# A change to a kernel

A Trainium2 kernel in raw Bass. Each change is traced through the code before it is run; then its result is given, and at the end why.

## The inputs

From the reference program:

~~~python
D_MODEL = 1024
BATCH = 1
SEQ = 256
DEPTH = 1
GRID_W = 64
CTX_LEN = 256
HEAD_DIM = 64
N_Q_HEADS = 8
N_KV_HEADS = 2
Q_PER_KV = N_Q_HEADS // N_KV_HEADS
ATTN_WIDTH = N_Q_HEADS * HEAD_DIM
KV_WIDTH = N_KV_HEADS * HEAD_DIM
WINDOW = 128
BLOCK = 128
ROPE_BASE = 10000.0
ROPE_PAIRS = HEAD_DIM // 4
CONV_WIDTH = D_MODEL // 2
CONV_K = 3
PEER_HEADS = 8
PEER_KEY_DIM = 256
PEER_N_KEYS = 128
PEER_N_EXPERTS = PEER_N_KEYS * PEER_N_KEYS
PEER_TOPK = 16
PEER_CHUNK = 128
N_MOD = 6
EPS = 1e-6
NEG_INF = -1e30
PROJ_SIZES = (ATTN_WIDTH, KV_WIDTH, KV_WIDTH, CONV_WIDTH, CONV_WIDTH, CONV_WIDTH, D_MODEL, D_MODEL)
PROJ_WIDTH = sum(PROJ_SIZES)
PROJ_SPLITS = tuple(int(s) for s in np.cumsum(PROJ_SIZES)[:-1])
KV_START = ATTN_WIDTH
KV_END = ATTN_WIDTH + 2 * KV_WIDTH
CHUNK = 64
N_META = 16
Q_BLOCK = 128
MLA_HEADS = 8
MLA_Q_RANK = 384
MLA_KV_RANK = 256
MLA_NOPE = 128
MLA_ROPE = 64
MLA_V = 128
ROPE_HALF = MLA_ROPE // 2
ROPE_THETA = 10000.0
GLA_HEADS = 4
GLA_DV = D_MODEL
def setup_inputs(seed=0):
    out = dict(first_inputs(seed))
    for name, value in second_inputs(seed + 1).items():
        if name != "x":
            out[name + "_2"] = value
    return out
def setup_inputs(seed=0):
    import zlib
    import numpy as np
    out = dict(_drawn_inputs(seed))
    spreads = {}
    factors = {'attn_sink': 5.771,
     'mla_q_norm_2': 8.0,
     'mla_kv_norm_2': 7.13,
     'qn_nope_2': 8.0,
     'qn_pe_2': 8.0,
     'kn_nope_2': 8.0,
     'kn_pe_2': 8.0,
     'gla_norm_2': 30.064,
     'gla_b_a_2': 3.889,
     'norm_ffn_2': 8.0}
    for name, (base, spread) in spreads.items():
        noise = np.random.default_rng([zlib.crc32(name.encode()), seed]).standard_normal(out[name].shape)
        drawn = base * np.exp(spread * noise) if base else spread * noise
        out[name] = jnp.asarray(drawn.astype(out[name].dtype))
    for name, factor in factors.items():
        out[name] = (out[name] * factor).astype(out[name].dtype)
    return out
~~~

## The kernel

This version passes the check below. Parts that the changes do not touch are left out, as marked.

~~~python
import math
import numpy as np
import concourse.bass as bass
from concourse import mybir
F32 = mybir.dt.float32
F32R = mybir.dt.float32r
U32 = mybir.dt.uint32
ALU = mybir.AluOpType
ACT = mybir.ActivationFunctionType
AX_X = mybir.AxisListType.X
P = 128
D = 1024
KD = D // P
T = 256
NT = T // P
CTX = 256
META = 16
TM = T + META
EPS = 1e-6
NEG = -1.0e30
HEAD = 64
GROUP = 4
WINDOW = 128
HEADS = 8
# ... lines 25 to 27 left out
LEVELS = 7
RING = 4
UNIT = KD * P
# ... lines 31 to 38 stand in the diff
MOD_ACC = 8
B_STAT = (3, 7)
B_SCORE = (4, 5)
B_PT = 6
# ... lines 43 to 63 left out
    at, n = {}, 0
# ... lines 65 to 80 left out
    ga, gv = w_in[:, 2304:3328], w_in[:, 3328:4352]
# ... lines 82 to 84 left out
    part = lambda i: w2[:, c[i]:c[i + 1]]
# ... lines 86 to 108 left out
    at, n = unit_table()
# ... lines 110 to 121 left out
    at, n = {}, 0
    for key, size in table:
        at[key] = (n, size)
# ... lines 125 to 142 left out
        first = i % (2 * half) < half
# ... lines 144 to 150 left out
        "iota": np.tile(np.arange(P), (P, 1)), "token": np.tile(i[:, None], (1, 64)),
# ... lines 152 to 154 left out
    place = np.where((i % HEAD < 32)[:, None], pos[None, :] // 64, pos[None, :] % 64).astype(f32)
# ... lines 156 to 160 left out
    first = {"rot": rotation(16), "cos": np.cos(angle), "sin": np.sin(angle),
             "mask": mask.transpose(1, 0, 2).reshape(P, -1)}
# ... lines 163 to 184 left out
        self.unit, self.ready, self.pairs, self.rows, self.cols = unit, ready, pairs, rows, cols
        self.engine, self.take = engine, take
        self.start, self.stop = True, True
        self.each = ()
def build(nc, stream, xc, metaT, vectors, common, consts1, consts2, keys1, keys2, w_a2, out):
    units, n_units = unit_table()
    top = [(nc.sbuf_base + 31) // 32 * 8]
    def place(name, shape, dtype=F32, at=None):
        size = math.prod(shape[1:])
        where = top[0] if at is None else at
        t = nc.alloc_sbuf_tensor_at(name, shape, dtype, offset=4 * where)
        if at is None:
            top[0] += (size + 7) // 8 * 8
        return t, where
    ring, _ = place("ring", [P, RING, UNIT])
    resid, _ = place("resid", [P, KD, T])
# ... lines 201 to 206 stand in the diff
    vec_at, n_vec = offsets(VECS)
    con_at, n_con = offsets(CONSTS)
    vec, _ = place("vec", [P, n_vec])
    con, _ = place("con", [P, n_con])
    mod, _ = place("mod", [P, 48, 2])
    scale1, _ = place("scale1", [P, KD, 2])
    scale2, _ = place("scale2", [P, KD])
    small, _ = place("small", [P, 32])
    half_gate, _ = place("half_gate", [P, KD])
# ... lines 216 to 223 stand in the diff
    def v_(name, i=0, n=1):
        a = vec_at[name][0] + i
        return vec[:, a:a + n]
# ... lines 227 to 229 left out
    ident, blk64, iota, ones = c_("ident"), c_("blk64"), c_("iota"), onesbuf[:, :]
# ... lines 231 to 233 left out
        def take(self, *shape):
            n = math.prod(shape)
            a = self.at
            self.at += n
            assert self.at <= self.n, (self.at, self.n)
            ap = self.t[:, a:a + n]
            if len(shape) == 2:
                ap = ap.rearrange("p (a b) -> p a b", a=shape[0])
            if len(shape) == 3:
                ap = ap.rearrange("p (a b c) -> p a b c", a=shape[0], b=shape[1])
            return ap
    gates_dram = {b: nc.dram_tensor(f"gates{b}", (P, P, P), F32, kind="Internal").ap() for b in (1, 2)}
    ps = nc.alloc_psum_tensor("ps", [P, 8, 512], F32)
    sems = {}
    def S(name):
        if name not in sems:
            sems[name] = nc.alloc_semaphore(name)
        return sems[name]
    def wait(eng, name, value):
        if value > 0:
            eng.wait_ge(S(name), value)
# ... lines 255 to 257 left out
    for unit in range(n_units):
# ... lines 259 to 263 left out
    def arrival(unit):
        return ring_full[place_of[unit]], 16 * nth_there[unit]
    def slot(unit):
        p = place_of[unit]
        return ring[:, p, :] if p < RING else s_area[:, (p - RING) * UNIT:(p - RING + 1) * UNIT]
# ... lines 269 to 286 left out
    G1.at = 3 * 2 * HALF
# ... lines 288 to 290 left out
    A2 = Space(arena, P * T)
# ... lines 292 to 297 left out
    hin, n2, sq2 = named("hin", KD, TM), A2.take(KD, TM), A2.take(KD, TM)
    cq_b, cqn, ckv_b, ckvn = named("cq", 3, T), A2.take(3, T), A2.take(2, TM), A2.take(2, TM)
    kpe_raw, kpe_n, kpe_rot = A2.take(TM), A2.take(TM), A2.take(TM)
    qnope, qnope_n = named("qnope", HEADS, T), named("qnope_n", HEADS, T)
    qpe, qpe_rot = named("qpe", 4, T), A2.take(4, T)
# ... lines 303 to 312 left out
    la, lb = G2.take(GLA_HEADS, TM), G2.take(GLA_HEADS, TM)
    silu_g = G2.take(KD, T)
    SA = Space(s_area, NT * HEADS * 2 * P)
# ... lines 316 to 321 stand in the diff
        out = []
        for shape in sizes:
# ... lines 324 to 345 left out
    acts = arena
    K = Space(gbuf, 10240)
# ... lines 348 to 351 left out
    gate_sum = K.take(2, 4)
    K.at = (K.at + 7) // 8 * 8
    picks_pos, _ = place("picks_pos", [P, 64], U32, at=gbuf_at + K.at)
# ... lines 355 to 370 stand in the diff
    def tile(group, unit, ready, pairs, rows, cols, engine, take):
        t = Tile(unit, ready, pairs, rows, cols, engine, take)
        if engine:
            taken[engine] += 1
        t.n, t.seq, t.bank = len(tiles), taken.get(engine, 0), len(tiles) % NPROJ
        tiles.append(t)
        group_of.setdefault(group, []).append(t.n)
    def std_pairs(unit, rhs, k=KD, at=0):
        return [(slot(unit)[:, at + i * P:at + (i + 1) * P], rhs[:, i]) for i in range(k)]
    def take_copy(dst):
        def f(kind, eng, src):
            return eng.copy(dst, src) if kind == "act" else eng.tensor_copy(dst, src)
        return f
    def take_func(dst, func):
        def f(kind, eng, src):
            return eng.activation(dst, src, func)
        return f
    def take_gate(dst):
        def f(kind, eng, src):
            return eng.activation(dst, src, ACT.Tanh, scale=0.5)
        return f
    def take_times(dst, other, scalar=None):
        def f(kind, eng, src):
            if scalar is None:
                return eng.tensor_tensor(dst, src, other, ALU.mult)
            return eng.scalar_tensor_tensor(dst, src, scalar, other, ALU.mult, ALU.mult)
        return f
    MOD_BANKS = (4, 5, 6, 7)
# ... lines 399 to 439 left out
    def v_pairs(u, src, t, n):
        return [(src[:, k, t:t + n], slot(u)[:, k * P:(k + 1) * P]) for k in range(KD)]
# ... lines 442 to 448 left out
        for _ in range((0, 2, 2, 1)[j]):
# ... lines 450 to 463 left out
        def f(kind, eng, src):
            chain(eng.tensor_tensor(z_b[:, i, :], src, gc_b[:, i, :], ALU.mult), eng)
            w = lambda tap: v_("conv_w", tap * 4 + i)
            chain(eng.tensor_scalar(conv_b[:, i, :], z_b[:, i, :], w(1), None, ALU.mult), eng)
            chain(eng.scalar_tensor_tensor(conv_b[:, i, 1:T], z_b[:, i, 0:T - 1], w(0), conv_b[:, i, 1:T],
                                           ALU.mult, ALU.add), eng)
            return eng.scalar_tensor_tensor(conv_b[:, i, 0:T - 1], z_b[:, i, 1:T], w(2), conv_b[:, i, 0:T - 1],
                                            ALU.mult, ALU.add)
# ... lines 472 to 496 left out
        def f(kind, eng, src):
            if n == 0:
                eng.wait_ge(S("taken_act"), sig1_taken)
            return eng.scalar_tensor_tensor(mixed[:, n, :], sga[:, n, :], 1.0, src, ALU.add, ALU.mult)
        return f
    def add_take(dst, gate, tmp):
        def f(kind, eng, src):
            chain(eng.scalar_tensor_tensor(tmp, gate, 1.0, src, ALU.add, ALU.mult), eng)
            return eng.tensor_tensor(dst, dst, tmp, ALU.add)
# ... lines 506 to 523 left out
        def f(kind, eng, src):
            dst = resid[:, n, :]
            if scalar is None:
                return eng.scalar_tensor_tensor(dst, src, 0.5, dst, ALU.mult, ALU.add)
            return eng.scalar_tensor_tensor(dst, src, scalar(n), dst, ALU.mult, ALU.add)
# ... lines 529 to 533 left out
    def group2(key, dst, ready, rhs, n, engine="act", k=KD, per=1, make=take_copy, width=None):
# ... lines 535 to 550 left out
    for i, u in enumerate(units["uq"]):
        for s in range(2):
            m = 2 * i + s
            dst = qnope[:, m, :] if m < HEADS else qpe[:, m - HEADS, :]
# ... lines 555 to 558 left out
    KT2 = [(0, P), (P, P), (T, META)]
    for half, u in enumerate(units["ukv_v"]):
        for t, (a, n) in enumerate(KT2):
# ... lines 562 to 571 stand in the diff
    gates2_taken = taken["act"]
    def wo_mla_take(n):
        def f(kind, eng, src):
            if n == 0:
                eng.wait_ge(S("taken_act"), gates2_taken)
            return eng.scalar_tensor_tensor(mixed2[:, n, :], sgate_a[:, n, :], 1.0, src, ALU.add, ALU.mult)
# ... lines 578 to 598 left out
    def pe_tiles(pe, numbers):
        for n in numbers:
            t = tiles[n]
            pe.wait_ge(S(arrival(t.unit)[0]), arrival(t.unit)[1])
            if t.ready:
                wait(pe, *t.ready)
            before = tiles[n - NPROJ] if n >= NPROJ else t
            if before.engine and n >= NPROJ:
                wait(pe, "taken_" + before.engine, before.seq)
            last = len(t.pairs) - 1
            for i, (lhs, rhs) in enumerate(t.pairs):
                for name in t.each:
                    wait(pe, name, i + 1)
                mm = pe.matmul(ps[0:t.rows, t.bank, 0:t.cols], lhs, rhs, start=(t.start and i == 0),
                               stop=(t.stop and i == last))
            mm.then_inc(S("tile_done"), 1)
    def take_tiles(kind, eng, numbers):
        for n in numbers:
            t = tiles[n]
            for m in weigh_at.get(n, ()):
                weigh_mod(kind, eng, m)
            if t.engine == kind:
                eng.wait_ge(S("tile_done"), n + 1)
                t.take(kind, eng, ps[0:t.rows, t.bank, 0:t.cols]).then_inc(S("taken_" + kind), 1)
# ... lines 623 to 632 stand in the diff
            self.each = each
            self.src = src
# ... lines 635 to 651 left out
        def act(self, eng):
            for r in self.ready:
                wait(eng, *r)
            for k in range(self.steps):
# ... lines 656 to 658 left out
                if self.each:
                    wait(eng, *self.each(k))
                eng.activation(self.squares[:, a, 0:self.cols], self.src[:, a, :], ACT.Square).then_inc(S("norm_squared"), 1)
            for g in range(len(self.groups)):
                eng.wait_ge(S("norm_inverted"), self.g0 + g + 1)
                r = self.root[:, (self.g0 + g) % 2, 0:self.cols]
# ... lines 665 to 670 stand in the diff
            for g, group in enumerate(self.groups):
                wait(eng, "norm_inverted", self.g0 + g - 1)
                bank = B_STAT[(self.g0 + g) % 2]
                for i, k in enumerate(group):
                    if self.each:
                        eng.wait_ge(S("norm_squared"), self.s0 + k + 1)
                    mm = eng.matmul(ps[:, bank, 0:self.cols], self.lhs, self.squares[:, k, 0:self.cols],
                                    start=(i == 0), stop=(i == len(group) - 1))
# ... lines 679 to 684 stand in the diff
                eng.wait_ge(S("norm_summed"), self.g0 + g + 1)
                chain(eng.tensor_scalar(r, ps[:, B_STAT[(self.g0 + g) % 2], 0:self.cols], 1.0 / self.width, EPS,
                                        ALU.mult, ALU.add), eng)
                eng.reciprocal(r, r).then_inc(S("norm_inverted"), 1)
            for r in self.ready:
                wait(eng, *r)
            n = len(self.groups)
            invert(0)
            for g in range(n):
# ... lines 694 to 700 left out
                for k in self.groups[g]:
                    ins = eng.scalar_tensor_tensor(self.dst(k), self.src[:, k, :], self.gain(k), root, ALU.mult, ALU.mult)
                    if self.done_each:
                        ins.then_inc(S(self.done_each), 1)
# ... lines 705 to 735 left out
    def early_hi(act, b, half, table="wq"):
        unit, h = units[f"{table}{b}"][0] + half // 2, halves(b, table) + half
# ... lines 738 to 742 left out
    def early_lo(dve, b, half, table="wq"):
        unit, h = units[f"{table}{b}"][0] + half // 2, halves(b, table) + half
# ... lines 745 to 748 left out
        def f(act, k):
            if k == KD - 2:
                early_hi(act, b, 0)
                early_hi(act, b, 1)
            if k == KD - 1:
                early_hi(act, b, 2)
# ... lines 755 to 757 left out
        def f(dve, root):
            for k in range(KD + ENTER_LAG):
                if k < KD:
                    dve.scalar_tensor_tensor(h_full[:, k, :], resid[:, k, :], gain(k), root, ALU.mult, ALU.mult)\
                       .then_inc(S("peer_in"), 1)
                j = k - ENTER_LAG
                if j < 0:
                    continue
                dve.wait_ge(S("hsplit_hi"), (b - 1) * KD + j + 1)
                hi, lo = hsplit[:, 0, j, :].bitcast(F32), hsplit[:, 1, j, :]
                if b == 1:
                    ins = dve.scalar_tensor_tensor(lo, h_full[:, j, :], mod[:, 24 + j, 0:1], hi, ALU.add, ALU.subtract)
                else:
                    ins = dve.tensor_tensor(lo, h_full[:, j, :], hi, ALU.subtract)
                ins.then_inc(S("hsplit_ready"), 1)
# ... lines 773 to 883 left out
    norm_ckv = Norm(ckv_b, sq2, 2, TM, [[0, 1]], ones, 256, rs2, [("norm_summed", 5)],
                    lambda k: v_("kv_norm", k), dst=lambda k: ckvn[:, k, :], done="ckv_ready")
    kpe3 = kpe_raw.rearrange("p (a t) -> p a t", a=1)
# ... lines 887 to 895 stand in the diff
                    [("o_gla_ready", 4), ("norm_summed", 27)], lambda k: v_("gla_norm", k % 2),
                    dst=lambda k: og_n[:, k, :], done="og_normed")
    ffn_taken = tiles[group_of["w_out"][-1]].seq
    norm_ffn = Norm(resid[:, :, :], sq2, KD, T, [list(range(KD))], ones, D, rs2, [],
                    None, apply=enter_peer(2, lambda k: v_("norm_ffn", k)), before_square=before_square(2),
                    each=lambda k: ("taken_dve", ffn_taken - KD + k + 1))
    rope_count = [0]
    class Rope:
        def __init__(self, items, n, rot, cos, sin, ready, tmp, done, taken=None):
# ... lines 905 to 957 left out
        def __init__(self, items, n_keys, key_tiles, scale, probs, pt, fill, ready, outs, step=None):
# ... lines 959 to 1085 left out
    for h in range(HEADS):
        outs2.append((region(h), attn2[:, h, :]))
        rows = slice((h % 2) * 64, (h % 2) * 64 + 64)
        for t in range(NT):
            q = slice(t * P, (t + 1) * P)
            items2.append(dict(
# ... lines 1092 to 1095 left out
                copy=h if t == NT - 1 else None, wait_out=h - 1))
    att2 = Attention(items2, TM, KT2, 192 ** -0.5, probs2, pt2,
                     pieces([group_of["gate_a"][4:], group_of["gate_b"]], len(items2)),
                     [("kn_ready", 1), ("rope2_ready", 2), ("taken_act", v2_taken)], outs2,
                     step=dict(pe=lambda eng, i: pe_gla_level(eng, i - 1), dve=lambda eng, i: dve_gla_level(eng, i),
                               act=lambda eng, i: act_gla_level(eng, i + 1)))
# ... lines 1102 to 1107 stand in the diff
                pe.wait_ge(S("gla_logit_taken"), 1)
            pe.matmul(ps[:, 4 + h % 3, 0:TM], wa2_b[0:16, h * P:(h + 1) * P], ga_b[0:16, :], start=True,
                      stop=True).then_inc(S("gla_logit"), 1)
    def dve_gla_decay(dve):
        dve.wait_ge(S("taken_act"), ga_taken)
# ... lines 1113 to 1135 left out
        act.activation(lb, lb, ACT.Exp, scale=-1.0).then_inc(S("gla_e"), 1)
        act.wait_ge(S("gla_e"), 1)
        act.activation(lb, lb, ACT.Ln, bias=1.0).then_inc(S("gla_log"), 1)
# ... lines 1139 to 1168 left out
        dist = t * LEVELS + n
# ... lines 1170 to 1183 left out
        src = ps[:, GLA_BANK, :].rearrange("p (h i) -> p h i", h=GLA_HEADS)
# ... lines 1185 to 1187 left out
        ins = dve.tensor_tensor(atmp, src, mask, ALU.mult)
# ... lines 1189 to 1191 left out
    def act_gla_level(act, m):
# ... lines 1193 to 1195 left out
        if n < LEVELS:
# ... lines 1197 to 1199 left out
            act.activation(gd, gd, ACT.Exp, scale=-1.0).then_inc(S("gla_fade"), 1)
    def pe_gla_level(pe, m):
# ... lines 1202 to 1204 left out
        wait(pe, "gla_kept", m)
# ... lines 1206 to 1208 left out
        mm.then_inc(S("gla_pair"), 1)
    def pe_gla_out(pe):
# ... lines 1211 to 1213 left out
        for h in range(GLA_HEADS):
            pe.transpose(ps[0:META, 3, h * P:(h + 1) * P], kdec[0][:, h, :], ident)
        for h in range(GLA_HEADS):
            mm = pe.transpose(ps[:, 6, h * P:(h + 1) * P], kdec[1][:, h, :], ident)
# ... lines 1218 to 1224 stand in the diff
            src = 2 if n == 0 else 0
            for h in range(GLA_HEADS):
                bank = 3 if h < 2 else 7
                mm = pe.matmul(ps[:, bank, (h % 2) * 256:(h % 2 + 1) * 256], kdecT[n][0:rows, h, :],
                               gv[0:rows, src, h * 256:(h + 1) * 256], start=True, stop=True)
            mm.then_inc(S("gla_state"), 1)
# ... lines 1231 to 1233 left out
        for t in range(NT):
            for h in range(GLA_HEADS):
                for e in range(2):
# ... lines 1237 to 1241 left out
                    if x % 4 == 3:
                        mm.then_inc(S("gla_o"), 1)
# ... lines 1244 to 1257 left out
    def act_gla_out(act):
        act.wait_ge(S("gla_turned"), 1)
        act.copy(kdecT[0][0:META, :, :], ps[0:META, 3, :].rearrange("p (h d) -> p h d", h=GLA_HEADS))
        act.copy(kdecT[1], ps[:, 6, :].rearrange("p (h d) -> p h d", h=GLA_HEADS)).then_inc(S("gla_turned_copied"), 1)
# ... lines 1262 to 1273 left out
        return pe.matmul(ps[:, bank, 0:T], w_lo, m_both[:, 0, :], start=False, stop=stop)
    UB = 4
# ... lines 1276 to 1282 stand in the diff
    TAKE_SLOT = 2 * TURN_UNIT + 4
    NQ = 16
    BEFORE = {"wq": 0, "u": NQ, "v": NQ + P}
    PER_BLOCK = NQ + 2 * P
    def halves(b, table):
        return ((b - 1) * PER_BLOCK + BEFORE[table]) * 2
    def banks_freed(b, table):
        return (b - 1) * (NQ + P + 4) + BEFORE[table]
    def peer_pe_scores(pe, b):
        pe.wait_ge(S("u_bank_free"), banks_freed(b, "u") + 4)
        pe.wait_ge(S(f"keys_loaded{b}"), 16)
        for t in range(NT):
            for j in range(16):
                bank = (4 if t == 0 else 0) + j // 4
                mm = pe.matmul(ps[:, bank, (j % 4) * P:(j % 4 + 1) * P],
                               q_area[:, j * T + t * P:j * T + (t + 1) * P], keys_area[:, j, :], start=True, stop=True)
                if j % 4 == 3:
                    mm.then_inc(S("peer_scored"), 1)
    def peer_act_scores(act, b):
        for m in range(8):
            t, n = m // 4, m % 4
# ... lines 1304 to 1310 stand in the diff
            eng.wait_ge(S("u_bank_free"), i * per + (banks_freed(b, table) + s + 1))
        if kind == "act":
            eng.wait_ge(S(arrival(unit)[0]), i * (16 * per // RING) + arrival(unit)[1])
        for half in range(2):
            hslot = (h0 + half) % HLRING
            raw = slot(unit)[:, half * HALF:(half + 1) * HALF]
            if kind == "pe":
                eng.wait_ge(S("split_hi"), i * 2 * per + (h0 + half + 1))
                eng.wait_ge(S("split_lo"), i * 2 * per + (h0 + half + 1))
                for n in range(KD // 2):
# ... lines 1321 to 1325 left out
                    mm = passes(eng, ps[:, s % 4, 0:T], w, m, k == 0, k == KD - 1)
                mm.then_inc(S("split_used"), 1)
            if kind == "act" and 2 * s + half >= ready:
                eng.wait_ge(S("split_used"), i * 2 * per + (h0 + half + HLRING * b - HLRING + 1))
                eng.copy(hl[:, hslot, 0, :], raw).then_inc(S("split_hi"), 1)
            if kind == "dve" and 2 * s + half >= ready:
                eng.wait_ge(S("split_hi"), i * 2 * per + (h0 + half + 1))
                eng.tensor_tensor(hl[:, hslot, 1, :], raw, hl[:, hslot, 0, :].bitcast(F32), ALU.subtract)\
# ... lines 1334 to 1340 stand in the diff
            for s in range(UB):
                u_unit(kind, eng, b, i, s, table=table)
    def load_gelu(act, b):
        act.activation(small[:, 15 + b:16 + b], v_("sink"), ACT.Gelu)
    def take_unit(eng, b, i, s, per=4, table="u"):
        eng.wait_ge(S("split_used"), i * 2 * per + (halves(b, table) + HLRING * b + 2 * s + 2))
        dst, func = (acts, ACT.Gelu) if table == "u" else (q_area, ACT.Copy)
        eng.activation(dst[:, ds(i * (per * T) + s * T, T)], ps[:, s % 4, 0:T], func).then_inc(S("u_bank_free"), 1)
    def topk_part(eng, i, q, n):
        t, h = i // 2, (i % 2) * ITEMS + q
        scores = s_area[:, t * 2048 + h * 256:t * 2048 + (h + 1) * 256]
        at = slice(q * TOPK, q * TOPK + 8)
        at8 = slice(q * TOPK + 8, (q + 1) * TOPK)
        both = [(x, scores[:, x * P:(x + 1) * P], tmpbuf[:, x * P:(x + 1) * P]) for x in range(2)]
# ... lines 1355 to 1375 left out
        if n == 6:
            eng.max(best[:, at], keybuf[:, :])
        if n == 7:
            eng.max_index(picks_pos[:, at], best[:, at], keybuf[:, :])
# ... lines 1380 to 1386 stand in the diff
    def lookup_part(eng, b, i, n):
        best = picks_best[:, i, :].rearrange("p (m k) -> p m k", k=TOPK)
        g4 = gates[:, i, :].rearrange("p (m k) -> p m k", k=TOPK)
        row = slice(i % 2 * 64, i % 2 * 64 + 64)
# ... lines 1391 to 1395 left out
        if n == 1:
            eng.tensor_scalar(rank1, pos_f, 1.0 / TOPK, -15.0 / 32, ALU.mult, ALU.add)
            eng.drain()
# ... lines 1399 to 1440 left out
        late = gates[:, 2:4, :].rearrange("p a b -> p (a b)")
# ... lines 1442 to 1444 left out
    def pool_scatter(pool, b):
# ... lines 1446 to 1448 left out
        for i in range(2):
            pool.wait_ge(S("picks_ready"), 2 * (b - 1) + i + 1)
            for head in range(ITEMS):
                wait(pool, "scattered", 16 * sent)
# ... lines 1453 to 1461 left out
    PER_ZERO = P * P // ZEROS // ZERO_PARTS
    def zero_part(eng, b, n):
# ... lines 1464 to 1520 stand in the diff
        at = s % GATE_RING
        dve.wait_ge(S(f"gates_in{at}"), i * 16 + 16 * ((b - 1) * N_IT + s // GATE_RING + 1))
        c = ds(i * (UB * T) + s * T, P)
        dve.tensor_tensor(acts[:, c], acts[:, c], gring[:, at, :], ALU.mult).then_inc(S("gate_applied"), 1)
    def v_loop(kind, eng, b):
        v_first = units[f"v{b}"][0]
        def last_banks(pe):
            for half in range(2):
                for s in (UB - 2, UB - 1):
                    h = halves(b, "v") + 2 * s + half
                    pe.wait_ge(S("split_hi"), (N_IT - 1) * 2 * UB + h + 1)
                    pe.wait_ge(S("split_lo"), (N_IT - 1) * 2 * UB + h + 1)
                for n in range(KD // 2):
                    for s in (UB - 2, UB - 1):
                        hslot = (halves(b, "v") + 2 * s + half) % HLRING
                        w = [hl[:, hslot, x, n * P:(n + 1) * P] for x in range(2)]
                        mm = wide_passes(pe, half * KD // 2 + n, w[0], w[1], csplit[:, s % CRING, :, :], False, s == UB - 1)
# ... lines 1538 to 1547 stand in the diff
                c = ds(i * (UB * T) + s * T, T)
                if kind == "act":
                    eng.wait_ge(S(arrival(unit)[0]), i * 16 + arrival(unit)[1])
                for half in range(2):
                    hslot = (h0 + half) % HLRING
                    part = slice(half * HALF, (half + 1) * HALF)
                    if kind == "act":
                        eng.wait_ge(S("split_used"), i * 2 * UB + (h0 + half + HLRING * b - HLRING + 1))
# ... lines 1556 to 1571 stand in the diff
                            w = [hl[:, hslot, x, n * P:(n + 1) * P] for x in range(2)]
                            mm = wide_passes(eng, half * KD // 2 + n, w[0], w[1], csplit[:, cslot, :, :],
                                             first and s == 0, False)
# ... lines 1575 to 1584 stand in the diff
        if kind == "pe":
            last_banks(eng)
    def peer_pe(pe, b):
        u_unit("pe", pe, b, 0, 0, first=True, table="wq")
        pe.wait_ge(S("peer_in"), KD * b)
        pe.drain().then_inc(S("split_used"), HLRING - EARLY)
# ... lines 1591 to 1597 left out
        u_loop("pe", pe, b, 1, TURN_UNIT // UB)
        for s in range(TURN_UNIT // UB * UB, P):
# ... lines 1600 to 1613 stand in the diff
        enter_act(act, b)
        for s in range(UB):
# ... lines 1616 to 1621 left out
        take_unit(act, b, NQ // UB, -1, table="wq")
        early_hi(act, b, 3, "u")
# ... lines 1624 to 1641 stand in the diff
            u_unit("dve", dve, b, 0, s, table="wq", ready=EARLY)
        u_loop("dve", dve, b, 1, NQ // UB, table="wq")
        for half in range(HLRING):
            early_lo(dve, b, half, "u")
        dve.wait_ge(S("peer_s_copied"), 8 * b)
        def between(n):
            i, step = divmod(n, ROUND_SLOTS)
            if i < ROUNDS and step < ITEMS * ITEM_SLOTS:
                topk_part(dve, i, *divmod(step, ITEM_SLOTS))
            elif i < ROUNDS:
# ... lines 1652 to 1666 stand in the diff
            src = ps[:, k, part * T:(part + 1) * T]
            if b == 1:
# ... lines 1669 to 1671 left out
        for k in range(KD + 1):
            half, n = divmod(k, KD // 2)
            if k < KD:
                if n < KD // 2 - 1:
                    dve.wait_ge(S("bank_final"), (b - 1) * (KD - 2) + half * (KD // 2 - 1) + n + 1)
                else:
                    dve.wait_ge(S("split_used"), used - 2 + 2 * half)
# ... lines 1679 to 1925 left out
~~~

## The check

Each version is built for the chip and then run in the instruction-level simulator with its race detector on. The run must end, and the outputs must be finite and agree with the reference within bounds. A version can fail by a data race, a semaphore race, a deadlock, NaN or inf, wrong values, a read of memory that it has not written, or a refusal by the build. The simulator fills memory that was never written with NaN and refuses most reads of bytes that still belong to an earlier tile.

## Change 1, to the kernel above

~~~diff
--- before.py
+++ after.py
@@ -31,8 +31,11 @@
 HALF = UNIT // 2
 HLRING = 4
 CRING = 4
-GRING = 4
-ACT_HOT = 4
+HOT_RING = 3
+PER_GROUP = 4
+N_GROUPS = P // PER_GROUP
+LATE = 12
+FIRST_LATE = P - LATE
 GATE_RING = 4
 ZEROS = 512
 NPROJ = 3
@@ -201,6 +204,9 @@
     s_area, _ = place("s_area", [P, NT * HEADS * 2 * P])
     arena, _ = place("arena", [P, P * T])
     gbuf, gbuf_at = place("gbuf", [P, 10240])
+    keybuf, _ = place("keybuf", [P, 2 * P])
+    tmpbuf, _ = place("tmpbuf", [P, 2 * P])
+    place("late_rest", [P, 4 * P])
     hl, _ = place("hl", [P, HLRING, 2, HALF], F32R, at=gbuf_at)
     hsplit, _ = place("hsplit", [P, 2, KD, T], F32R, at=gbuf_at + 2 * HLRING * HALF)
     csplit, _ = place("csplit", [P, CRING, 2, T], F32R, at=gbuf_at + 2 * HLRING * HALF + 2 * KD * T)
@@ -216,8 +222,6 @@
     twice_w, _ = place("twice_w", [P, 2, KD])
     onesbuf, _ = place("onesbuf", [P, P])
     topbuf, _ = place("topbuf", [P, 2, TOPK])
-    keybuf, _ = place("keybuf", [P, 2 * P])
-    tmpbuf, _ = place("tmpbuf", [P, 2 * P])
     gring, _ = place("gring", [P, GATE_RING, P])
     zeros, _ = place("zeros", [P, ZEROS])
     assert top[0] * 4 <= nc.sbuf_usable_end, (top[0] * 4, nc.sbuf_usable_end)
@@ -316,6 +320,7 @@
     sgate_a, sgate_b = SA.take(KD, T), SA.take(KD, T)
     gq, gk = A2.take(GLA_HEADS, T), A2.take(GLA_HEADS, TM)
     gv = A2.take(3, D)
+    gv_rows = A2.take(2, TM)
     assert hin.shape[1] * TM >= 4 * GLA_HEADS * P and P == T // 2
     def over(first, *sizes):
         at = arena_at(first)
@@ -355,16 +360,14 @@
     picks_key, _ = place("picks_key", [P, 2, 64], U32, at=gbuf_at + K.at + 64)
     picks_at, _ = place("picks_at", [P, 2, 64], U32, at=gbuf_at + K.at + 192)
     K.take(320)
+    late, _ = place("late", [P, LATE, P], at=gbuf_at + K.at)
+    assert K.at + LATE * P <= 10240 + 8 * P
     hit = s_area[:, 0:64 * TOPK].rearrange("p (c a) -> p c a", a=TOPK)
     KINDS = 5
-    sel = s_area[:, 1024:1024 + KINDS * P].rearrange("p (c t) -> p c t", c=KINDS)
-    hot1 = gbuf[:, 0:GRING * 8 * P].rearrange("p (r t i) -> p r t i", r=GRING, t=8)
-    hot2 = gbuf[:, GRING * 8 * P:2 * GRING * 8 * P].rearrange("p (r t i) -> p r t i", r=GRING, t=8)
     H = Space(s_area, NT * HEADS * 2 * P)
-    H.take(1664)
-    first_rows = [H.take(P) for _ in range(3)]
-    hot_dist = [H.take(ACT_HOT, P) for _ in range(2)]
-    first_rows += [H.take(P) for _ in range(5)]
+    hot1 = H.take(HOT_RING, PER_GROUP, P)
+    hot2 = H.take(HOT_RING, PER_GROUP, P)
+    sel = H.take(KINDS, P)
     tiles = []
     taken = {"act": 0, "dve": 0}
     group_of = {}
@@ -562,10 +565,16 @@
             pairs = [(ckvn[:, k, a:a + n], slot(u)[:, k * 512:(k + 1) * 512]) for k in range(2)]
             tile("ukv_v", u, None, pairs, n, 512, "act", take_copy(v2[0:n, t, half * 512:(half + 1) * 512]))
     v2_taken = taken["act"]
+    def gv_take(i):
+        def f(kind, eng, src):
+            wait(eng, "gv_turned", i - 1)
+            return eng.copy(gv_rows[:, i % 2, :], src)
+        return f
+    gv_tile, gv_seq = [], []
     for i, u in enumerate(units["gv"]):
-        for t, (a, n) in enumerate(KT2):
-            tile("gv", u, None, v_pairs(u, n2, a, n), n, P, "act", take_copy(gv[0:n, t, i * P:(i + 1) * P]))
-    gv_taken = taken["act"]
+        tile("gv", u, None, std_pairs(u, n2), P, TM, "act", gv_take(i))
+        gv_tile.append(len(tiles) - 1)
+        gv_seq.append(taken["act"])
     group2("gg", silu_g, None, nT, T, make=lambda d: take_func(d, ACT.Silu))
     group2("gate_a", sgate_a, None, nT, T, make=take_gate)
     group2("gate_b", sgate_b, None, nT, T, make=take_gate)
@@ -623,10 +632,40 @@
     def pieces(group, parts):
         n = group_of[group] if isinstance(group, str) else [m for g in group for m in g]
         return [n[len(n) * i // parts:len(n) * (i + 1) // parts] for i in range(parts)]
+    GV_GROUPS = ((0,), (1,), (), (2,), (3,), (), (4,), (5,), (), (6,), (7,), ())
+    GV_HALF = 4
+    def pe_gv_turn(pe, i):
+        pe.wait_ge(S("taken_act"), gv_seq[i])
+        if i == GV_HALF:
+            pe.wait_ge(S("gv_kept"), 1)
+        for t, (a, n) in enumerate(KT2):
+            mm = pe.transpose(ps[0:n, 4 + t, i % GV_HALF * P:(i % GV_HALF + 1) * P], gv_rows[:, i % 2, a:a + n], ident)
+        mm.then_inc(S("gv_turned"), 1)
+    def act_gv_keep(act, half):
+        act.wait_ge(S("gv_turned"), GV_HALF * (half + 1))
+        for t, (a, n) in enumerate(KT2):
+            ins = act.copy(gv[0:n, t, half * 512:(half + 1) * 512], ps[0:n, 4 + t, :])
+        ins.then_inc(S("gv_kept"), 1)
+    def gv_fill(kind, eng, g):
+        for i in GV_GROUPS[g]:
+            if kind == "pe":
+                pe_tiles(eng, gv_tile[i:i + 1])
+                if i:
+                    pe_gv_turn(eng, i - 1)
+            else:
+                take_tiles("act", eng, gv_tile[i:i + 1])
+                if i == GV_HALF:
+                    act_gv_keep(eng, 0)
+        if g == len(GV_GROUPS) - 1:
+            if kind == "pe":
+                pe_gv_turn(eng, len(gv_tile) - 1)
+            else:
+                act_gv_keep(eng, 1)
     norm_count = [0, 0, 0]
     class Norm:
         def __init__(self, src, squares, n, cols, groups, lhs, width, root, ready, gain, dst=None, done=None, apply=None, fill=None,
-                     each=None, done_each=None, before_square=None):
+                     each=None, done_each=None, before_square=None, beside=None):
+            self.beside = beside
             self.before_square = before_square
             self.fill = fill
             self.done_each = done_each
@@ -665,6 +704,8 @@
                 eng.sqrt(r, r).then_inc(S("norm_rooted"), 1)
                 if self.fill:
                     take_tiles("act", eng, self.fill[g])
+                if self.beside:
+                    self.beside("act", eng, g)
         def pe(self, eng):
             if not self.each:
                 eng.wait_ge(S("norm_squared"), self.s0 + 1)
@@ -679,6 +720,8 @@
                 mm.then_inc(S("norm_summed"), 1)
                 if self.fill:
                     pe_tiles(eng, self.fill[g])
+                if self.beside:
+                    self.beside("pe", eng, g)
         def dve(self, eng):
             def invert(g):
                 r = self.root[:, (self.g0 + g) % 2, 0:self.cols]
@@ -887,9 +930,9 @@
     norm_kpe = Norm(kpe3, sq2, 1, TM, [[0]], blk64, 64, rs2, [("norm_summed", 6)],
                     lambda k: v_("kn_pe"), dst=lambda k: kpe_n, done="kpe_ready")
     norm_qn = Norm(qnope, sq2, HEADS, T, flat_groups(HEADS), ones, P, rs2, [("taken_act", uq_taken), ("norm_summed", 7)],
-                   lambda k: v_("qn_nope"), dst=lambda k: qnope_n[:, k, :], done="qn_ready", fill=pieces("gv", 12)[:HEADS])
+                   lambda k: v_("qn_nope"), dst=lambda k: qnope_n[:, k, :], done="qn_ready", beside=gv_fill)
     norm_qpe = Norm(qpe, sq2, 4, T, flat_groups(4), blk64, 64, rs2, [("norm_summed", 15)],
-                    lambda k: v_("qn_pe"), dst=lambda k: qpe[:, k, :], done="qpe_ready", fill=pieces("gv", 12)[HEADS:])
+                    lambda k: v_("qn_pe"), dst=lambda k: qpe[:, k, :], done="qpe_ready", beside=lambda kind, eng, g: gv_fill(kind, eng, HEADS + g))
     norm_kn = Norm(knope, sq2, HEADS, TM, flat_groups(HEADS), ones, P, rs2, [("taken_act", uk_taken), ("norm_summed", 19)],
                    lambda k: v_("kn_nope"), dst=lambda k: knope_n[:, k, :], done="kn_ready", fill=pieces([group_of["gg"][4:], group_of["gate_a"][:4]], HEADS))
     norm_gla = Norm(o_gla, sq2, KD, T, [[2 * h, 2 * h + 1] for h in range(GLA_HEADS)], ones, 256, rs2,
@@ -1102,6 +1145,7 @@
     GLA_BANK = 3
     def pe_gla_decay(pe):
         pe.wait_ge(S("taken_act"), ga_taken)
+        pe.wait_ge(S("gv_kept"), 2)
         pe.wait_ge(S("wa2_loaded"), 16)
         for h in range(GLA_HEADS):
             if h == 3:
@@ -1218,7 +1262,7 @@
         mm.then_inc(S("gla_turned"), 1)
         pe_tiles(pe, group_of["wo_mla"][1:2])
         pe.wait_ge(S("gla_turned_copied"), 1)
-        pe.wait_ge(S("taken_act"), gv_taken)
+        pe.wait_ge(S("gv_kept"), 2)
         pe.wait_ge(S("norm_inverted"), 27)
         for n in range(2):
             rows = META if n == 0 else P
@@ -1276,7 +1320,7 @@
     N_IT = P // UB
     ITEMS = 4
     ROUNDS = NT * HEADS // ITEMS
-    ITEM_SLOTS, LOOK_SLOTS = 10, 18
+    ITEM_SLOTS, LOOK_SLOTS = 9, 18
     ROUND_SLOTS = ITEMS * ITEM_SLOTS + LOOK_SLOTS
     EXP_LAG = 2
     TURN_UNIT = ROUNDS * ROUND_SLOTS // 2 + 1
@@ -1304,7 +1348,7 @@
             act.wait_ge(S("peer_scored"), (b - 1) * 8 + m + 1)
             act.copy(s_area[:, t * 2048 + n * 512:t * 2048 + (n + 1) * 512],
                      ps[:, (4 if t == 0 else 0) + n, :]).then_inc(S("peer_s_copied"), 1)
-    def u_unit(kind, eng, b, i, s, per=4, extra=None, first=False, table="u", ready=0):
+    def u_unit(kind, eng, b, i, s, per=4, extra=None, first=False, table="u", ready=0, take=True):
         unit = units[f"{table}{b}"][0] + s
         h0 = halves(b, table) + 2 * s
         if kind == "pe":
@@ -1334,7 +1378,7 @@
                    .then_inc(S("split_lo"), 1)
             if kind == "dve" and extra:
                 extra(2 * s + half)
-        if kind == "act" and not (first and s < 2):
+        if kind == "act" and take and not (first and s < 2):
             take_unit(eng, b, i, s - 2, per, table)
     def u_loop(kind, eng, b, it0, it1, table="u"):
         with eng.Fori(it0, it1) as i:
@@ -1380,7 +1424,7 @@
             eng.match_replace(tmpbuf[:, :], best[:, at], keybuf[:, :], NEG)
         if n == 8:
             eng.max(best[:, at8], tmpbuf[:, :])
-        if n == 9:
+            eng.drain()
             eng.max_index(picks_pos[:, at8], best[:, at8], tmpbuf[:, :])
         eng.drain()
     ROUND = 1.5 * 2.0 ** 23
@@ -1464,57 +1508,71 @@
         rows = gates_dram[b].rearrange("j i t -> j (i t)")[:, n * PER_ZERO * ZEROS:(n + 1) * PER_ZERO * ZEROS]
         wide = zeros[:, :].rearrange("p (o n) -> p o n", o=1).broadcast_to([P, PER_ZERO, ZEROS])
         eng.dma_start(rows.rearrange("j (o n) -> j o n", o=PER_ZERO), wide).then_inc(S(f"zeroed{b}"), 16)
-    NG = P // 8
-    HOT_AHEAD = 2
+    FIRST_STEP = FIRST_LATE - 1
+    STEPS = LATE
+    def groups_of(step):
+        return [g for g in range(N_GROUPS) if g * STEPS // N_GROUPS == step]
+    def on_act(g):
+        return 1 + g % 2
     def base(b):
-        return (b - 1) * (NG + GRING)
-    def dve_hots(dve, b, g, slot_):
-        if g < 2:
-            dve.wait_ge(S("split_used"), halves(b, "u") + HLRING * b + 2 * P - 3 + g)
-        else:
-            dve.wait_ge(S("e_ready"), base(b) + g + 1)
-        c = slice(g * 8, g * 8 + 8)
-        dve.tensor_tensor(hot1[:, slot_, :, :], sel[:, 0, c].rearrange("p (t o) -> p t o", o=1).broadcast_to([P, 8, P]),
-                          iota.rearrange("p (o i) -> p o i", o=1).broadcast_to([P, 8, P]), ALU.is_equal)
-        if g == 1:
-            dve.wait_ge(S("e_ready"), base(b) + g + 1)
-        for t in range(ACT_HOT, 8):
-            ins = dve.tensor_scalar(hot2_row(g, t), iota, sel[:, 1, g * 8 + t:g * 8 + t + 1],
-                                    sel[:, 2, g * 8 + t:g * 8 + t + 1], ALU.is_equal, ALU.mult)
+        return (b - 1) * N_GROUPS
+    def hot_slot_free(eng, b, g):
+        if g >= HOT_RING:
+            eng.wait_ge(S("e_ready"), base(b) + g - HOT_RING + 1)
+    def dve_hots(dve, b, g):
+        hot_slot_free(dve, b, g)
+        at = g * PER_GROUP
+        c = slice(at, at + PER_GROUP)
+        dve.tensor_tensor(hot1[:, g % HOT_RING, :, :],
+                          sel[:, 0, c].rearrange("p (t o) -> p t o", o=1).broadcast_to([P, PER_GROUP, P]),
+                          iota.rearrange("p (o i) -> p o i", o=1).broadcast_to([P, PER_GROUP, P]), ALU.is_equal)
+        for t in range(on_act(g), PER_GROUP):
+            ins = dve.tensor_scalar(hot2[:, g % HOT_RING, t, :], iota, sel[:, 1, at + t:at + t + 1],
+                                    sel[:, 2, at + t:at + t + 1], ALU.is_equal, ALU.mult)
         ins.then_inc(S("hots_dve"), 1)
-    def hot2_row(g, t):
-        return first_rows[t] if g == 0 else hot2[:, g % GRING, t, :]
-    def act_hots(act, b, g, slot_):
+    def act_hots(act, b, g):
         if g == 0:
             act.wait_ge(S("sel_taken"), b)
-        dist = hot_dist[slot_ % 2]
-        one = lambda c, t: sel[:, c, g * 8 + t:g * 8 + t + 1]
-        for t in range(ACT_HOT):
-            ins = act.activation(dist[:, t, :], iota, ACT.Abs, bias=one(3, t))
+        hot_slot_free(act, b, g)
+        one = lambda c, t: sel[:, c, g * PER_GROUP + t:g * PER_GROUP + t + 1]
+        row = lambda t: hot2[:, g % HOT_RING, t, :]
+        for t in range(on_act(g)):
+            ins = act.activation(row(t), iota, ACT.Abs, bias=one(3, t))
         ins.then_inc(S("hot_dist_ready"), 1)
-        act.wait_ge(S("hot_dist_ready"), g + ((b - 1) * NG + 1))
-        if g > 0:
-            act.wait_ge(S("e_ready"), base(b) + g + 1)
-        for t in range(ACT_HOT):
-            ins = act.activation(hot2_row(g, t), dist[:, t, :], ACT.Relu, bias=one(2, t), scale=one(4, t))
+        act.wait_ge(S("hot_dist_ready"), base(b) + g + 1)
+        for t in range(on_act(g)):
+            ins = act.activation(row(t), row(t), ACT.Relu, bias=one(2, t), scale=one(4, t))
         ins.then_inc(S("hots_act"), 1)
-    def e_banks(slot_):
-        return ps[:, 2 * slot_:2 * slot_ + 2, :].rearrange("p s n -> p (s n)")
-    def pe_gates(pe, b, g, slot_):
-        pe.wait_ge(S("hots_dve"), g + ((b - 1) * NG + 1))
-        pe.wait_ge(S("hots_act"), g + ((b - 1) * NG + 1))
-        pe.wait_ge(S("gated"), g + (base(b) + 1))
-        for t in range(8):
-            mm = pe.matmul(e_banks(slot_)[:, t * P:(t + 1) * P], hot1[:, slot_, t, :], hot2_row(g, t),
+    def e_bank(g):
+        return ps[:, 4 + g % 4, :].rearrange("p (t i) -> p i t", t=PER_GROUP)
+    def pe_gates(pe, b, g):
+        pe.wait_ge(S("hots_dve"), base(b) + g + 1)
+        pe.wait_ge(S("hots_act"), base(b) + g + 1)
+        if g >= 4:
+            pe.wait_ge(S("gated"), base(b) + g - 3)
+            pe.wait_ge(S("late_kept"), base(b) + g - 3)
+        for t in range(PER_GROUP):
+            mm = pe.matmul(ps[:, 4 + g % 4, t * P:(t + 1) * P], hot1[:, g % HOT_RING, t, :], hot2[:, g % HOT_RING, t, :],
                            start=True, stop=True)
         mm.then_inc(S("e_ready"), 1)
-    def dve_multiply(dve, b, g, slot_):
+    def acts_of(g):
+        return acts[:, :].rearrange("p (i t) -> p i t", t=T)[:, :, P + g * PER_GROUP:P + (g + 1) * PER_GROUP]
+    def dve_multiply(dve, b, g):
         if g == 0:
-            dve.wait_ge(S("u_bank_free"), banks_freed(b + 1, "wq"))
-        dve.wait_ge(S("e_ready"), g + (base(b) + GRING + 1))
-        a8 = acts[:, :].rearrange("p (i t) -> p i t", t=T)[:, :, ds(g * 8 + P, 8)]
-        src = e_banks(slot_).rearrange("p (t i) -> p i t", t=8)
-        dve.tensor_tensor(a8, a8, src, ALU.mult).then_inc(S("gated"), 1)
+            dve.wait_ge(S("u_bank_free"), banks_freed(b, "u") + FIRST_LATE + 4)
+        dve.wait_ge(S("e_ready"), base(b) + g + 1)
+        a4 = acts_of(g)[:, 0:FIRST_LATE, :]
+        dve.tensor_tensor(a4, a4, e_bank(g)[:, 0:FIRST_LATE, :], ALU.mult).then_inc(S("gated"), 1)
+    def act_keep_late(act, b, g):
+        act.wait_ge(S("e_ready"), base(b) + g + 1)
+        if g == 0 and b > 1:
+            act.wait_ge(S("late_used"), b - 1)
+        act.copy(late[:, :, g * PER_GROUP:(g + 1) * PER_GROUP], e_bank(g)[:, FIRST_LATE:P, :]).then_inc(S("late_kept"), 1)
+    def dve_multiply_late(dve, b):
+        dve.wait_ge(S("late_kept"), base(b + 1))
+        dve.wait_ge(S("u_bank_free"), banks_freed(b + 1, "wq"))
+        a = acts[:, FIRST_LATE * T:].rearrange("p (i t) -> p i t", t=T)[:, :, P:T]
+        dve.tensor_tensor(a, a, late[:, :, :], ALU.mult).then_inc(S("late_used"), 1)
     def ds(a, n):
         return bass.ds(a, n) if not isinstance(a, int) else slice(a, a + n)
     def multiply(dve, b, i, s):
@@ -1538,10 +1596,24 @@
                     if n < KD // 2 - 1:
                         mm.then_inc(S("bank_final"), 1)
                 mm.then_inc(S("split_used"), 2)
+        def first_weights():
+            for half in range(2):
+                h = halves(b, "v") + half
+                part = slice(half * HALF, (half + 1) * HALF)
+                if kind == "act":
+                    if half == 0:
+                        eng.wait_ge(S(arrival(v_first)[0]), arrival(v_first)[1])
+                    eng.wait_ge(S("split_used"), h + HLRING * b - HLRING + 1)
+                    eng.copy(hl[:, h % HLRING, 0, :], slot(v_first)[:, part]).then_inc(S("split_hi"), 1)
+                if kind == "dve":
+                    eng.wait_ge(S("split_hi"), h + 1)
+                    eng.tensor_tensor(hl[:, h % HLRING, 1, :], slot(v_first)[:, part], hl[:, h % HLRING, 0, :].bitcast(F32),
+                                      ALU.subtract).then_inc(S("split_lo"), 1)
         def body(i, first, last):
             for s in range(UB):
                 if kind == "pe" and last and s >= UB - 2:
                     continue
+                split_ahead = first and s == 0
                 unit = v_first + s
                 cslot = s % CRING
                 h0 = halves(b, "v") + 2 * s
@@ -1556,16 +1628,22 @@
                         if half == 0:
                             eng.wait_ge(S("gate_applied"), i * UB + ((b - 1) * P + s + 1))
                             eng.copy(csplit[:, cslot, 0, :], acts[:, c]).then_inc(S("csplit_hi"), 1)
-                        eng.copy(hl[:, hslot, 0, :], slot(unit)[:, part]).then_inc(S("split_hi"), 1)
+                        if not split_ahead:
+                            eng.copy(hl[:, hslot, 0, :], slot(unit)[:, part]).then_inc(S("split_hi"), 1)
                     if kind == "dve":
                         if half == 0:
                             eng.wait_ge(S("csplit_hi"), i * UB + ((b - 1) * P + s + 1))
-                            eng.tensor_tensor(csplit[:, cslot, 1, :], acts[:, c], csplit[:, cslot, 0, :].bitcast(F32),
-                                              ALU.subtract)
-                        eng.wait_ge(S("split_hi"), i * 2 * UB + (h0 + half + 1))
-                        eng.tensor_tensor(hl[:, hslot, 1, :], slot(unit)[:, part], hl[:, hslot, 0, :].bitcast(F32),
-                                          ALU.subtract).then_inc(S("split_lo"), 1)
+                            ins = eng.tensor_tensor(csplit[:, cslot, 1, :], acts[:, c],
+                                                    csplit[:, cslot, 0, :].bitcast(F32), ALU.subtract)
+                            if split_ahead:
+                                ins.then_inc(S("csplit_first"), 1)
+                        if not split_ahead:
+                            eng.wait_ge(S("split_hi"), i * 2 * UB + (h0 + half + 1))
+                            eng.tensor_tensor(hl[:, hslot, 1, :], slot(unit)[:, part], hl[:, hslot, 0, :].bitcast(F32),
+                                              ALU.subtract).then_inc(S("split_lo"), 1)
                     if kind == "pe":
+                        if split_ahead and half == 0:
+                            eng.wait_ge(S("csplit_first"), b)
                         eng.wait_ge(S("split_hi"), i * 2 * UB + (h0 + half + 1))
                         eng.wait_ge(S("split_lo"), i * 2 * UB + (h0 + half + 1))
                         for n in range(KD // 2):
@@ -1575,10 +1653,17 @@
                         mm.then_inc(S("split_used"), 1)
                 if kind == "dve" and not (last and s >= UB - 2):
                     multiply(eng, b, i, s + 2)
+        first_weights()
+        if kind == "act":
+            take_unit(eng, b, N_IT, -1)
         if kind == "dve":
+            for g in groups_of(STEPS - 1):
+                dve_multiply(eng, b, g)
             for s in range(2):
                 multiply(eng, b, 0, s)
         body(0, True, False)
+        if kind == "dve":
+            dve_multiply_late(eng, b)
         with eng.Fori(1, N_IT - 1) as i:
             body(i, False, False)
         body(N_IT - 1, False, True)
@@ -1600,14 +1685,12 @@
             u_unit("pe", pe, b, 0, s)
             if s == TURN_UNIT:
                 pe_turn(pe, b)
-        pe.drain().then_inc(S("e_ready"), GRING)
-        pe.drain().then_inc(S("gated"), GRING)
-        pe.wait_ge(S("u_bank_free"), banks_freed(b, "u") + P + 2)
-        pe_gates(pe, b, 0, 0)
+            if s >= FIRST_STEP:
+                for g in groups_of(s - FIRST_STEP):
+                    pe_gates(pe, b, g)
         pe.wait_ge(S("u_bank_free"), banks_freed(b + 1, "wq"))
-        for g in range(1, NG):
-            pe_gates(pe, b, g, g % GRING)
-        pe.wait_ge(S("gated"), b * (NG + GRING))
+        pe.wait_ge(S("gated"), base(b + 1))
+        pe.wait_ge(S("late_kept"), base(b + 1))
         v_loop("pe", pe, b)
     def peer_act(act, b):
         act.drain().then_inc(S("u_bank_free"), 4)
@@ -1624,18 +1707,31 @@
         peer_act_scores(act, b)
         load_gelu(act, b)
         exp_at = {(i * ROUND_SLOTS + ITEMS * ITEM_SLOTS) // 2 + EXP_LAG: i for i in range(ROUNDS)}
-        for s in range(P):
+        for s in range(FIRST_STEP):
             u_unit("act", act, b, 0, s, first=True, ready=HLRING)
             if s in exp_at:
                 i = exp_at[s]
                 act.wait_ge(S("gates_shifted"), ROUNDS * (b - 1) + i + 1)
                 act.activation(gates[:, i, :], gates[:, i, :], ACT.Exp).then_inc(S("gates_exp"), 1)
-        act_hots(act, b, 0, 0)
-        take_unit(act, b, N_IT, -2)
-        take_unit(act, b, N_IT, -1)
-        for g in range(1, NG):
-            act_hots(act, b, g, g % GRING)
-        act.wait_ge(S("gated"), b * (NG + GRING))
+        first = groups_of(0)
+        act_hots(act, b, first[0])
+        u_unit("act", act, b, 0, FIRST_STEP)
+        for g in first[1:]:
+            act_hots(act, b, g)
+        take_unit(act, b, 0, FIRST_STEP - 1)
+        for step in range(STEPS):
+            s = FIRST_STEP + step
+            u_unit("act", act, b, 0, s + 1, take=False)
+            if step:
+                now = groups_of(step)
+                act_hots(act, b, now[0])
+                for g in groups_of(step - 1):
+                    act_keep_late(act, b, g)
+                for g in now[1:]:
+                    act_hots(act, b, g)
+            take_unit(act, b, 0, s)
+        for g in groups_of(STEPS - 1):
+            act_keep_late(act, b, g)
         v_loop("act", act, b)
     def peer_dve(dve, b):
         for s in range(UB):
@@ -1652,15 +1748,20 @@
                 lookup_part(dve, b, i, step - ITEMS * ITEM_SLOTS)
             if n == TAKE_SLOT:
                 take_turned(dve, b)
-        for s in range(P):
+        for s in range(FIRST_STEP):
             u_unit("dve", dve, b, 0, s, extra=between, ready=HLRING)
-        for g in range(HOT_AHEAD):
-            dve_hots(dve, b, g, g)
-        for g in range(NG):
-            if g + HOT_AHEAD < NG:
-                dve_hots(dve, b, g + HOT_AHEAD, (g + HOT_AHEAD) % GRING)
-            dve_multiply(dve, b, g, g % GRING)
-        dve.wait_ge(S("gated"), b * (NG + GRING))
+        first = groups_of(0)
+        for g in first[:-1]:
+            dve_hots(dve, b, g)
+        u_unit("dve", dve, b, 0, FIRST_STEP)
+        dve_hots(dve, b, first[-1])
+        for step in range(STEPS):
+            if step:
+                for g in groups_of(step - 1):
+                    dve_multiply(dve, b, g)
+                for g in groups_of(step):
+                    dve_hots(dve, b, g)
+            u_unit("dve", dve, b, 0, FIRST_STEP + step + 1)
         v_loop("dve", dve, b)
         used = halves(b + 1, "wq") + HLRING * b
         def add_half(k, part):
~~~

### Trace

1. The hunks in order.
 - Constants: HOT_RING 3, PER_GROUP 4, N_GROUPS 32, LATE 12, FIRST_LATE 116.
 - keybuf and tmpbuf move to right after gbuf, followed by late_rest (512 words).
 - gv_rows is added in A2.
 - `late` is placed at gbuf_at + K.at. hot1, hot2 and sel are carved from s_area.
 - The gv projection now runs with TM columns, then is transposed into banks 4 to 6 (semaphores gv_turned, gv_kept). Norm gains `beside`.
 - pe_gla_decay and the state matmuls wait for gv_kept.
 - ITEM_SLOTS goes from 10 to 9, with a drain between max and max_index. u_unit gains `take`.
 - The gate groups are rewritten: hots, gates in banks 4 to 7, multiply, keep_late, multiply_late.
 - v_loop gains first_weights, take_unit for the last unit, csplit_first and dve_multiply_late. The PE, ACT and DVE peer loops interleave 12 steps.

2. gv: can PE and ACT block each other? Tile 0 is group 0. In group 1 PE runs tile 1, then turn 0, which waits `gv_seq[0]`. ACT's take of tile 2 waits gv_turned 1, so row 0 is free again. At i = 4 PE runs tile 4, then turn 3, which makes gv_turned 4. ACT takes tile 4 (needs gv_turned 3) and runs keep 0 (needs 4). PE then does tile 5 and turn 4 behind gv_kept 1. At g = 11 turn 7 runs and keep 1 waits for 8. No cycle. `ps[0:n, 4 + t, ...]` is 16 rows for t = 2, matching `gv[0:n, t, ...]`. Tiles use banks 0 to 2 and statistics banks 3 and 7. Some prior users of banks 4 to 6 are in left-out lines.

3. s_area: 1536 + 1536 + 640 = 3712 of 4096. sel now sits at 3072..3711, over scores of t = 1. ROUND_SLOTS is 54, TURN_UNIT 109, TAKE_SLOT 222, which falls in unit 111, before FIRST_STEP 115. All four top-k rounds end at slot 216, so those scores are already consumed on VectorE. ACT's hot2 writes wait sel_taken. This use is sound as printed.

4. Group schedule: g*12//32 gives step 0 groups 0,1,2; step 1 groups 3,4,5; step 2 groups 6,7; step 11 groups 30,31.
 - First trips: PE runs u115, gates 0 to 2, u116, gates 3 to 5. DVE runs hots 0,1, u115, hots 2, u116, multiply 0 to 2, hots 3 to 5, u117. ACT runs hots 0, u115, hots 1,2, take 114, u116, take 115, u117, hots 3, keep 0 to 2, hots 4,5, take 116.
 - multiply 0 waits 116 + 4 frees, which is take 115, in ACT step 0. gates 4 wait gated 1 and late_kept 1; both come before the hots that gates 4 also needs or do not depend on gates 4.
 - Middle, step 2: hots 6 wait e_ready 4 (gate 3), keeps 3 to 5 follow, hots 7 wait e_ready 5. gate 7 needs gated 4, from multiply 3, which precedes hots 6 on DVE.
 - Last: hots 30 wait e_ready 28, hots 31 wait 29, gates 30 and 31 come after u126, and keeps 30 and 31 close ACT's part. There is no deadlock.

5. PSUM: gates write bank 4 + g%4 while u units use s%4, so they are apart. Both ACT's keep and DVE's multiply read the same bank. Could they read it at once? Both wait only `e_ready` of g, and nothing orders the two reads. The Trainium skill's PSUM page says that two engines on one bank and quadrant at the same time collide, reads against reads included. This stands open: whether the checker treats two reads as a conflict is not shown by any printed line. In the first trip ACT keeps 0 in step 1 and DVE multiplies 0 after take 115, so overlap is possible.

6. Operands: `dve_multiply` takes one PSUM input and one SBUF input, which is legal. acts below unit 116 are disjoint from the units 116 to 127 that ACT is still writing. In act_hots the Abs-to-Relu update in place is guarded by hot_dist_ready. The slot ring waits e_ready of g-3.

7. first_weights: h = halves(v) uses the slots of u126; ACT waits split_used for h + 4b - 3, so u126's half is used. DVE waits split_hi. The body skips its splits for s = 0, so the counts agree. take_unit(N_IT, -1) handles unit 127 on bank 3, and PE waits banks_freed(b + 1, "wq"). csplit_first orders the unincremented low part for PE. This closes.

8. Where does `late` lie, and what else uses those words before its read? `late` starts at gbuf_at + K.at and is 12*128 = 1536 words. The assert demands K.at + 1536 <= 10240 + 1024, so K.at <= 9728. csplit is at gbuf_at + 2*4*512 + 2*8*256 = 8192 and has 4*2*256 = 2048 words, so it ends at exactly 10240. Slot 3 is 9728..10239.
 For the two not to meet, `late` would have to end by 8192, inside hl or hsplit, which the u units still use while the keeps run. So with K.at at most 9728, `late` covers at least all of csplit slot 3, or other live words. The exact K.at is left out; the late_rest size suggests it is close to 9728.
 The parts over keybuf and tmpbuf are harmless, since top-k has ended.

9. When is `late` read? DVE's order is: multiply of groups 30 and 31, two multiplies, `body(0, True, False)`, then `dve_multiply_late(eng, b)`. In body(0), s runs 0 to 3 and `cslot = s % CRING`. At s = 3 ACT does `eng.copy(csplit[:, cslot, 0, :], acts[:, c])` into slot 3, after gate_applied reaches 4. That is met by DVE's multiply at s = 1 of the same body. DVE then waits csplit_hi for s = 3 and writes `csplit[:, cslot, 1, :]`, also slot 3. Only then does it read `late`.
 So words 9728..10239 hold unit 3's high and low parts of acts. At K.at = 9728 those are late rows 0 to 3, the gates of units 116 to 119.

10. Does some wait save the data? dve_multiply_late waits late_kept and u_bank_free, both already met; neither holds ACT's csplit copy back. late_used is awaited only by the next block's first keep. ACT's part of the overwrite is ordered on every schedule: ACT's keep before ACT's copy, and the copy before DVE's read through csplit_hi. So ACT's copy is a stale-value fault rather than an unordered access. In iteration 1, slots 2 and 3 wait for gate_applied counts that DVE raises after the late multiply. Only a K.at below 9216 would add a race on slots 0 and 1.

11. Effect: for tokens 128 to 255, units 116 to 119 are multiplied by activation values of unit 3 in place of mostly zero gates. All 128 partitions contribute, so 512 experts enter densely per token. The numbers are finite, since acts and csplit are written. On a chip they would then flow through the v matmuls into resid and out.

12. Weighing: the overwrite of `late` by csplit slot 3 is certain whatever the timing. The shared-bank read of step 5 is only possible and depends on the checker's treatment of reads. Another K.at could add a race on slots 0 and 1, or an assert. The forecast is finite but wrong values.

Verdict before the run: it gives wrong values (chance of passing: 10 in 100).

### Result

The version failed with a data race.

~~~text
PsumBankConflict: PSUM bank conflict (core 0): Activation READ(ps) and the earlier DVE READ(ps) both use PSUM bank 4, partitions 0-31, and nothing orders them: the earlier instruction is DVE instruction #903 and engine Activation is only synchronized with DVE instructions through #896.
Prior Instruction I-7133 : DVE TensorTensor wait:S[e_ready]>=1 out=[dt.float32@arena_52_set+128:[[32768, 128], [256, 116], [1, 4]]] in=[dt.float32@arena_52_set+128:[[32768, 128], [256, 116], [1, 4]], dt.float32@ps_set+2048:[[4096, 128], [1, 116], [128, 4]]] op=AluOpType.mult  update:S[gated]++1
Current Instruction I-3108 : ACT TensorCopy wait:S[e_ready]>=1 out=[dt.float32@late_75_set:[[1536, 128], [128, 12], [1, 4]]] in=[dt.float32@ps_set+2164:[[4096, 128], [1, 12], [128, 4]]]  update:S[late_kept]++1
~~~

## Trying a fix

Step 5: ACT's I-3108 waits only `e_ready` 1; DVE's I-7133 (#903) reads bank 4 beside it, ACT being synchronized only through #896. Making the multiply wait for `late_kept` orders them without deadlock at the last groups. Steps 8 and 9 hold also, so `dve_multiply_late` moves ahead of csplit.

~~~diff
--- before.py
+++ after.py
@@ -1562,4 +1562,5 @@
             dve.wait_ge(S("u_bank_free"), banks_freed(b, "u") + FIRST_LATE + 4)
         dve.wait_ge(S("e_ready"), base(b) + g + 1)
+        dve.wait_ge(S("late_kept"), base(b) + g + 1)
         a4 = acts_of(g)[:, 0:FIRST_LATE, :]
         dve.tensor_tensor(a4, a4, e_bank(g)[:, 0:FIRST_LATE, :], ALU.mult).then_inc(S("gated"), 1)
@@ -1660,9 +1661,8 @@
             for g in groups_of(STEPS - 1):
                 dve_multiply(eng, b, g)
+            dve_multiply_late(eng, b)
             for s in range(2):
                 multiply(eng, b, 0, s)
         body(0, True, False)
-        if kind == "dve":
-            dve_multiply_late(eng, b)
         with eng.Fori(1, N_IT - 1) as i:
             body(i, False, False)
~~~

Each keep needs only gates whose hots DVE issued before that multiply, so the new wait closes no cycle; the last keeps precede ACT's `v_loop`. The late multiply now precedes the first `gate_applied`, hence every csplit write, and its wait for unit 127 is met by `take_unit(N_IT, -1)` before ACT's body. Left-out uses of `late`'s words or of banks 4 to 7 could still hide a fault, but the printed orders agree. Chance of passing: 80 in 100.

The patched version passed the check.

The pass confirms that the patch cures the shared-bank read: each multiply now waits for its keep. The patched version was not run on a chip. It gives up the freedom of the two reads to come in either order, and holds the first `multiply` calls behind the take of unit 127. Moving `dve_multiply_late` was not tested alone, so the overwrite of `late` remains unproven. The forecast names left-out uses as a risk only.

## Why change 1 failed

The deciding rule is on the Trainium skill's PSUM page: two engines must not access one bank and quadrant at once, reads against reads included, and disjoint columns do not help. Before the change only `dve_multiply` read the output of the gate matmuls, so there was no second reader. A chip would be harmed whenever the reads overlap: the page reports error 1004 and says that colliding readers mostly get wrong data.

The trace in hindsight. Step 5 held the fault: "Both wait only `e_ready` of g, and nothing orders the two reads." It stayed open on "whether the checker treats two reads as a conflict", although the page it cited counts reads against reads. Step 12 then called the pair "only possible". The assumption was that timing decides; the missing order is itself what the check reports. These reads come before `body(0, True, False)`, so the check stopped ahead of the fault that the forecast chose.

Steps 8 to 10 recount the space correctly: csplit is words 8192 to 10239, the assert allows K.at up to 9728, and slot 3 is filled before `dve_multiply_late` reads `late`. That second fault is likely real, but no run showed it; in the patched version the read comes before every csplit write of its block. Step 11 misjudges its size. When ACT copies unit 3 into slot 3, its values have already been multiplied by their own mostly zero gates. At K.at = 9728, late rows 2 and 3 would hold only the low parts. So 512 experts would not enter densely; units 116 to 119 would mainly lose their own gates.

To carry over. When a change adds a second engine that reads the same quadrant of a PSUM bank, check that one reader is ordered after the other, by a wait on its semaphore or through a chain of waits. A shared wait on the producing matmul orders neither reader against the other.
